# A change to a kernel

A Trainium2 kernel in Tile. Each change is traced through the code before it is run; then its result is given, and at the end why.

## The inputs

From the reference program:

~~~python
D_MODEL = 1024
BATCH = 1
SEQ = 128
DEPTH = 1
DEC_BATCH = 1
DEC_SEQ = 1024
PAST_LEN = 128
GRID_W = 64
N_HEADS_A = 8
DK_A = 64
DV_A = 2 * DK_A
E_A = N_HEADS_A * DV_A
N_HEADS_R = 8
DK_R = 64
DV_R = 2 * DK_R
E_R = N_HEADS_R * DV_R
CHUNK = 128
Q_BLOCK = 128
ROPE_BASE = 10000.0
QA_W = N_HEADS_A * 2 * DK_A
KA_W = N_HEADS_A * 2 * DK_A
VA_W = E_A
ZA_W = E_A
QR_W = N_HEADS_R * DK_R
KR_W = N_HEADS_R * DK_R
VR_W = E_R
ZR_W = E_R
IN_W = QA_W + KA_W + VA_W + ZA_W + QR_W + KR_W + VR_W + ZR_W
IN_SPLITS = (QA_W, QA_W + KA_W, QA_W + KA_W + VA_W, QA_W + KA_W + VA_W + ZA_W,
             QA_W + KA_W + VA_W + ZA_W + QR_W, QA_W + KA_W + VA_W + ZA_W + QR_W + KR_W,
             QA_W + KA_W + VA_W + ZA_W + QR_W + KR_W + VR_W)
DEEPNORM_ALPHA = (2.0 * DEPTH) ** 0.25
DEEPNORM_BETA = (8.0 * DEPTH) ** -0.25
MOD_EPS = 1e-6
LN_EPS = 1e-5
kernel_name = "diff_retention_adaln_prefix_step"
F32 = jnp.float32
_first_inputs = setup_inputs
~~~

The reference program's inputs, by name, type and shape:

~~~text
x_prompt: float32 [1, 128, 1024]
x_sample: float32 [1, 1024, 1024]
cache_attn_k: float32 [1, 1, 128, 8, 128]
cache_attn_v: float32 [1, 1, 128, 8, 128]
state_ret_fwd: float32 [1, 1, 8, 64, 128]
state_ret_bwd: float32 [1, 1, 8, 64, 128]
c: float32 [1, 1024]
c_ctx: float32 [1024]
w_mod: float32 [1, 1024, 3072]
b_mod: float32 [1, 3072]
w_in: float32 [1, 1024, 7168]
lam_params: float32 [1, 4, 64]
subln_g: float32 [1, 128]
ret_decay: float32 [1, 2, 8]
ret_gn_g: float32 [1, 1024]
w_pa: float32 [1, 1024, 1024]
w_pr: float32 [1, 1024, 1024]
w_gate: float32 [1, 1024, 2048]
b_gate: float32 [1, 2048]
w_out: float32 [1, 1024, 1024]
ln_g: float32 [1, 1024]
ln_b: float32 [1, 1024]
~~~

## The kernel

This version passes the check below. Parts that the changes do not touch are left out, as marked.

~~~python
import heapq
import math
from contextlib import ExitStack
import numpy as np
import concourse.bass as bass
import concourse.tile as tile
from concourse import mybir
from concourse._compat import with_exitstack
F32 = mybir.dt.float32
F32R = mybir.dt.float32r
AF = mybir.ActivationFunctionType
ALU = mybir.AluOpType
AX = mybir.AxisListType
PSUM = bass.MemoryType.PSUM
P = 128
D = 1024
KT = D // P
NL = 1024
NT = NL + P
NTILE = NT // P
NH = 8
CW = 384
# ... lines 23 to 31 left out
class Sched:
    LAG = 0.2
    def __init__(self):
        self.t = 0.0
        self.e = {"act": 0.0, "dve": 0.0, "pool": 0.0}
        self.held = {"dve": [], "pool": []}
# ... lines 38 to 41 left out
        self.ready = {}
    def op(self, eng, cost, after=None, port=False):
        s = max(self.e[eng], self.t + self.LAG if after is None else after)
        if port:
            other = "pool" if eng == "dve" else "dve"
            mine, theirs = self.held[eng], self.held[other]
# ... lines 48 to 50 left out
            mine.append((s, s + cost))
# ... lines 52 to 55 left out
        self.e[eng] = s + cost
        return self.e[eng] + self.LAG
    def later(self, at, fn, tag=None):
# ... lines 59 to 61 left out
        if tag is not None:
            self.pend.setdefault(tag, []).append(h)
    @staticmethod
    def call(h):
        if h:
            h.pop()()
    def guard(self, tag, bufs):
        h = self.pend.get(tag, [])
        while len(h) >= bufs:
            self.call(h.pop(0))
# ... lines 72 to 80 left out
    def bank(self, tag):
        tok = [None]
        self.banks.setdefault(tag, []).append(tok)
# ... lines 84 to 92 left out
    def run(self, streams, until):
        live = self.live = list(streams)
        while not until():
            self.due()
            nxt = [self.q[0][0]] if self.q else []
            for g in live:
                r = self.ready.get(g, 0.0)
# ... lines 100 to 102 left out
                if r <= self.t:
                    try:
                        self.ready[g] = next(g)
# ... lines 106 to 108 left out
                nxt.append(r)
# ... lines 110 to 113 left out
def hybrid_step(ctx: ExitStack, tc: tile.TileContext, I: dict, O: dict):
# ... lines 115 to 124 left out
    def act(out, in_, func=AF.Copy, after=None, **kw):
        nc.scalar.activation(out, in_, func, **kw)
        extra = sum(not isinstance(v, (int, float)) for v in kw.values())
        return sch.op("act", 0.06 + out.free_size() / 1200 + 0.09 * extra, after)
    def in_sbuf(*aps):
        return all(a.tensor.space != PSUM for a in aps)
    def v_tt(out, a, b, op, after=None):
        nc.vector.tensor_tensor(out, a, b, op=op)
        return sch.op("dve", 0.07 + out.free_size() / 960, after, in_sbuf(a, b))
    def v_ts(out, a, s1, s2, op0, op1=None, after=None, fast=False):
        kw = {} if op1 is None else {"op1": op1}
        nc.vector.tensor_scalar(out, a, s1, s2, op0=op0, **kw)
        return sch.op("dve", 0.12 + out.free_size() / (1920 if fast else 960), after, in_sbuf(out, a))
    def v_stt(out, a, s, b, op0, op1, after=None, **kw):
        nc.vector.scalar_tensor_tensor(out, a, s, b, op0=op0, op1=op1, **kw)
        return sch.op("dve", 0.12 + a.free_size() / 960, after, in_sbuf(a, b))
    def v_recip(out, a, after=None):
        nc.vector.reciprocal(out, a)
        return sch.op("dve", 0.07 + out.free_size() * 0.00625, after)
    def v_bn(out, a, after=None):
        nc.vector.bn_stats(out, a)
        return sch.op("dve", 0.07 + a.free_size() / 960, after)
    def p_tt(out, a, b, op, after=None):
        nc.gpsimd.tensor_tensor(out, a, b, op=op)
        return sch.op("pool", 0.2 + out.free_size() * (0.17 if op == ALU.pow else 0.00205), after, True)
    def p_ts(out, a, s1, op0, after=None):
        nc.gpsimd.tensor_scalar(out, a, s1, None, op0=op0)
        return sch.op("pool", 0.2 + out.free_size() * 0.0013, after, True)
    def hi_of(out, src, after=None):
        return act(out, src, after=after)
    def lo_of(eng, out, src, hi, after=None):
        return (v_tt if eng == "v" else p_tt)(out, src, hi.bitcast(F32), ALU.subtract, after)
    def rstd_of(out, var, eps, after=None):
        f = p_ts(out, var, eps, ALU.add, after)
        return p_tt(out, out, mhalf[:, 0:out.free_size()], ALU.pow, f)
    def dma(out, in_):
        nc.sync.dma_start(out=out, in_=in_)
# ... lines 162 to 170 left out
    RSd = tc.dram_tile((NH, NTILE, P), F32, name="RSd")
    gated = tc.dram_tile((16, P), F32, name="gated")
    const = ctx.enter_context(tc.tile_pool(name="const", bufs=1))
    big = ctx.enter_context(tc.tile_pool(name="big", bufs=1))
    wp = ctx.enter_context(tc.tile_pool(name="wp", bufs=2))
    pz = ctx.enter_context(tc.tile_pool(name="pz", bufs=1))
    PS = {}
    def psum_pool(es, tag, bufs):
        pool = es.enter_context(tc.tile_pool(name="ps_" + tag, bufs=bufs, space=PSUM, reuse_waits="tile"))
        PS[tag] = (pool, bufs)
        sch.banks.pop(tag, None)
    def room(tag):
        return sch.room(tag, PS[tag][1])
    def psum(tag, shape=(P, 512)):
        return PS[tag][0].tile(list(shape), F32, tag=tag, name=tag), sch.bank(tag)
    def psum_now(tag):
        t, tok = psum(tag)
        tok[0] = 0.0
        return t
    psum_pool(ctx, "dn", 2)
    Y = big.tile([P, 2, KT, NT], F32R, name="Y")
    ident = const.tile([P, P], F32, name="ident")
    ones = const.tile([P, 2], F32, name="ones")
    mhalf = const.tile([P, 16], F32, name="mhalf")
    bg = const.tile([P, 16], F32, name="bg")
    bm = const.tile([P, 24], F32, name="bm")
    subg = const.tile([P, 1], F32, name="subg")
    gng = const.tile([P, NH], F32, name="gng")
    nlam = const.tile([P, 1], F32, name="nlam")
    class Job:
        def __init__(self, kind, srcs, rhs, evac, gate=None, pool2=None, pre=None, need=None):
            self.kind, self.srcs, self.rhs, self.evac = kind, srcs, rhs, evac
            self.gate, self.pool2, self.pre = gate, pool2, pre
            self.raw, self.hi, self.lo = [], [], []
            self.ready = 0.0
            self.need = need
        def load(self):
            for s in self.srcs:
# ... lines 209 to 223 stand in the diff
        def k_step(self, ps, hi, lo, k, cs):
            mm(ps, hi[0][:, k, :], self.rhs(k)[:, 0, cs], k == 0, False)
            mm(ps, hi[0][:, k, :], self.rhs(k)[:, 1, cs], False, False)
            mm(ps, lo[0][:, k, :], self.rhs(k)[:, 0, cs], False, k == KT - 1)
        def run(self):
            yield self.ready
            hi, lo = self.views()
            if self.kind == "W":
                for c in range(NC):
                    cs = slice(c * CW, (c + 1) * CW)
                    yield room("dn")
                    if self.pre is not None:
                        self.pre(c)
                    ps, tok = psum("dn")
                    for k in range(KT):
                        if self.need is not None and c == 0:
                            yield self.need(k)
                        self.k_step(ps[:, :CW], hi, lo, k, cs)
                        if k < KT - 1:
                            yield 0
                    tok[0] = self.evac(c, ps[:, :CW])
                    yield 0
            else:
                for i in range(NTILE):
                    ts = slice(i * P, (i + 1) * P)
                    yield room("dn")
                    ps, tok = psum("dn")
                    for k in range(KT):
                        h, l = hi[k // 4][:, k % 4, :], lo[k // 4][:, k % 4, :]
# ... lines 253 to 260 left out
    def dense(nxt, mark):
# ... lines 262 to 264 left out
        cur.split("v")
# ... lines 266 to 268 left out
        while cur is not None:
            if ahead is not None:
                ahead.split()
# ... lines 272 to 279 left out
    def y_of(k):
        return Y[:, :, k, :]
    def load_decays(dec, kx, lp):
        rd = I["ret_decay"]
        dma(dec[:, 0:16], rd.rearrange("d h -> (d h)").partition_broadcast(P))
        rp = rd.rearrange("d (q two) -> two d q", two=2)
        for r in range(2):
            dst = dec[r * 64:(r + 1) * 64, 16:24].rearrange("p (d q) -> p d q", d=2)
            dma(dst, rp[r].partition_broadcast(64))
            dma(dec[r * 64:(r + 1) * 64, 24:32], rd[r].partition_broadcast(64))
        dma(kx, I["ret_kexp"])
        dma(lp, I["lam_params"].partition_broadcast(P))
    def phase_h(first, load_decays):
        es = ExitStack()
        p0 = es.enter_context(tc.tile_pool(name="p0", bufs=1, reuse_waits="tile"))
        with es:
            xnT = p0.tile([P, KT, NT], F32, name="xnT")
            cond = p0.tile([P, KT, 2], F32, name="cond")
            sc = p0.tile([P, KT, 2], F32, name="sc")
            sh = p0.tile([P, KT, 2], F32, name="sh")
            m1 = p0.tile([P, KT, 2], F32, name="m1")
            def p0x(name):
                return p0.tile([P, D], F32, tag="xt", name=name, bufs=6)
            xt, wm = [], {}
            def load_x(i):
                if i in (6, 7):
                    t = pz.tile([P, NT], F32, tag="o_sb", name="xt", bufs=2)[:, :D]
                elif i == 8:
                    t = wp.tile([P, 1024], F32, tag="raw", name="raw", bufs=3)
                else:
# ... lines 310 to 333 stand in the diff
            act(sc, cond, AF.Tanh, scale=0.5)
            v_stt(sc, sc, 1.0, cond, ALU.add, ALU.mult)
            v_ts(sc, sc, 0.5, None, ALU.mult)
            nrm = {}
            def stats(i):
                st = p0.tile([P, 2, 6], F32, tag="st", name="st", bufs=2)
                for g in range(2):
                    v_bn(st[:, g, :], xt[i][:, g * 512:(g + 1) * 512])
                mv = p0.tile([P, 2], F32, tag="mv", name="mv", bufs=4)
                nc.vector.bn_aggr(mv, st)
                rs = p0.tile([P, 2], F32, tag="rs", name="rs", bufs=4)
                rstd_of(rs[:, 0:1], mv[:, 1:2], MOD_EPS)
                nrm[i] = (mv, rs)
            scb = []
            def cond_rows(r):
                scb.append(p0.tile([P, D], F32, name=f"scb{r}"))
                for g in range(2):
                    ps = psum_now("a")
# ... lines 352 to 382 stand in the diff
                    v_stt(rs[:, 1:2], mv[:, 0:1], -1.0, rs[:, 0:1], ALU.mult, ALU.mult)
                    act(xt[i], xt[i], AF.Identity, scale=rs[:, 0:1], bias=rs[:, 1:2])
                else:
                    v_ts(xt[i], xt[i], mv[:, 0:1], rs[:, 0:1], ALU.subtract, ALU.mult, fast=True)
            by = "vvavavavv"
            stats(0)
            stats(1)
            normalise(0)
            cond_rows(0)
            cond_rows(1)
            for i in range(NTILE):
                if i + 2 < NTILE:
                    stats(i + 2)
                if i + 1 < NTILE:
                    normalise(i + 1)
                for g in range(2):
                    tp = psum_now("tp")
                    for k in range(4):
                        kk = g * 4 + k
# ... lines 402 to 441 stand in the diff
                hi, lo = vw[n]
                for c in range(NC):
# ... lines 444 to 468 stand in the diff
        return last_parts
    def v_job(p, pool2):
        def evac(i, ps):
            hh = pz.tile([P, CW], F32R, tag="goh", name="vh", bufs=2)[:, :256].rearrange("p (h d) -> p h d", h=2)
            ll = pz.tile([P, CW], F32R, tag="gol", name="vl", bufs=2)[:, :256].rearrange("p (h d) -> p h d", h=2)
            p2 = ps.rearrange("p (h d) -> p h d", h=2)
            f = hi_of(hh, p2)
            f = lo_of("v", ll, p2, hh, f)
            if i == NTILE - 1:
                nv = pz.tile([P, CW], F32, tag="gt", name="nv", bufs=2)[:, :256]
                f = max(f, act(nv, ps))
                dma(O["nv"][:, p * 256:(p + 1) * 256], nv)
                done["v", 2 * p] = done["v", 2 * p + 1] = True
            vd = Vd.rearrange("h p s i d -> p s i h d")
            dma(vd[:, 0, 1 + i, 2 * p:2 * p + 2], hh.bitcast(F32))
            dma(vd[:, 1, 1 + i, 2 * p:2 * p + 2], ll.bitcast(F32))
            return f
        return Job("V", [I["w_va"][p, 0], I["w_va"][p, 1]], y_of, evac, pool2=pool2)
    def phase_a():
        es_ps = ExitStack()
        early = es_ps.enter_context(tc.tile_pool(name="early", bufs=1))
# ... lines 490 to 496 left out
        def r_job(nm, p):
            def evac(c, ps):
                cs = slice(c * CW, (c + 1) * CW)
                if nm == "qr":
                    R[nm, p] = P_A["qz"]
                    for e in range(2):
                        rows = slice(e * 64, (e + 1) * 64)
                        f = act(P_A["qz"][rows, e, cs], ps[rows])
# ... lines 505 to 511 left out
            return Job("W", [I["w_" + nm][p]], y_of, evac,
                       gate=lambda: 0.0 if p == 0 or ("core", 2 * p - 1) in done else None)
        def k_parts(dst, hb, lb):
            for m in range(2):
                r, o = slice(m * 64, m * 64 + 64), slice(64 - m * 64, 128 - m * 64)
                dma(dst(r, m), hb[r])
                dma(dst(o, m), lb[r])
        def qk_job(kind, h):
            k = kind == "k"
            st = {}
            def evac(c, ps):
# ... lines 523 to 539 left out
                f3 = p_tt(rt[:, :n], rt[:, :n], sw[:, :n], ALU.add, max(f2, f3))
                def fin():
                    ca = slice(c * CW, (c + 1) * CW)
                    if k:
                        f = hi_of(hh[:, ca], rt)
                        lo_of("p", ll[:, ca], rt, hh[:, ca], f)
                    else:
                        f = act(hh[:, ca], rt, scale=0.125)
                        v_stt(ll[:, ca], rt, 0.125, hh[:, ca].bitcast(F32), ALU.mult, ALU.subtract, f)
# ... lines 549 to 557 left out
            return Job("W", [I["w_ka" if k else "w_qa"][h]], y_of, evac)
        def load_small():
            dma(bg, I["b_gate"])
            dma(subg, I["subln_g"])
            dma(gng, I["ret_gn_g"])
# ... lines 563 to 565 left out
        first = [r_job("qr", 0), r_job("kr", 0)]
        todo.append(qk_job("k", 0))
        last_parts = phase_h(first, lambda: load_decays(dec, kx, lp))
# ... lines 569 to 582 left out
        def decays():
            dma(RE, I["ret_const"][:, 4:6])
            cst = pa.tile([P, 4, P], F32, tag="inn", name="cst", bufs=2)
            dma(cst, I["ret_const"][:, 0:4])
# ... lines 587 to 591 left out
            nc.vector.tensor_reduce(sm, lpr, axis=AX.X, op=ALU.add)
            yield sch.op("dve", 0.2)
            act(sm, sm, AF.Exp)
            tmp = pa.tile([P, NTILE, P], F32, tag="U", name="tmp")
            y, s, s2, acc, yc, ln, big_y = [tmp[:, n, 0:32] for n in range(7)]
            big_y = big_y.bitcast(mybir.dt.uint32)
            yield act(y, dec, AF.Exp, scale=math.log(2.0))
            v_tt(nlam, sm[:, 1:2], sm[:, 0:1], ALU.subtract)
            v_ts(nlam, nlam, LAM_INIT, None, ALU.subtract)
            v_ts(yc, y, 0.5, None, ALU.min)
            v_ts(s, yc, -1.0, 2.0, ALU.mult, ALU.add)
# ... lines 603 to 606 left out
            for n in (13, 11, 9, 7, 5, 3, 1):
                v_tt(acc, acc, s2, ALU.mult)
                v_ts(acc, acc, 1.0 / n, None, ALU.add)
            v_stt(lg, acc, -2.0, s, ALU.mult, ALU.mult)
            v_ts(big_y, y, 0.5, None, ALU.is_gt)
            v_ts(ln, y, -1.0, 1.0, ALU.mult, ALU.add)
# ... lines 613 to 617 left out
            v_ts(kdec, kdec, 0.125, None, ALU.mult)
            act(g128, lg[:, 24:32], AF.Exp, scale=float(P))
            for h in range(NH):
                ef = pz.tile([P, CW], F32, tag="tz", name="ef", bufs=2)
                eb = pa.tile([P, CW], F32, tag="rt", name="eb", bufs=2)
                act(ef[:, :P], cst[:, 0, :], AF.Exp, scale=lg[:, h:h + 1])
                yield act(eb[:, :P], cst[:, 1, :], AF.Exp, scale=lg[:, 8 + h:9 + h])
                v_tt(ef[:, :P], ef[:, :P], cst[:, 2, :], ALU.mult)
                v_tt(eb[:, :P], eb[:, :P], cst[:, 3, :], ALU.mult)
                v_tt(DT[:, h, :], ef[:, :P], eb[:, :P], ALU.add)
        def cache():
            ts = {}
            for n, nm in enumerate(("ck", "cv")):
                ts[nm] = pa.tile([P, NTILE * P], F32, tag=f"KD{n}", name="cache")
                dma(ts[nm][:, :NH * P], I[nm].rearrange("p h c -> p (h c)"))
            yield sch.t + 8.0
            for nm in ("ck", "cv"):
# ... lines 635 to 637 left out
                f = hi_of(hh.bitcast(F32R), t)
# ... lines 639 to 650 left out
        def vr_job(p):
            def evac(i, ps):
                if i == 0:
                    R["vr", p] = pa.tile([P, NTILE, 256], F32, tag="vr", name="vr")
                f = act(R["vr", p][:, i, :], ps)
                if i == NTILE - 1:
                    done["vr", p] = f
                return f
            return Job("V", [I["w_vr"][p, 0], I["w_vr"][p, 1]], y_of, evac, pool2=pw2)
# ... lines 660 to 662 left out
        def load_s0(h):
            if h < NH:
                S0[h] = pa.tile([P, P], F32, tag="s0", name="s0", bufs=2)
                dma(S0[h], I["s0"][h])
        def core():
# ... lines 668 to 670 left out
            for p in range(4):
# ... lines 672 to 674 left out
                for d in range(2):
                    rt_f = act(RT[:, d, :], RE[:, d, :], AF.Exp, scale=lg[:, 16 + d * 4 + p:17 + d * 4 + p])
                KD = [pa.tile([P, NTILE, 2, 64], F32, tag=f"KD{e}", name="KD") for e in range(2)]
                for g0, gn in GR:
# ... lines 679 to 682 left out
                    for e in range(2):
                        for d in range(2):
                            col = d * 8 + 2 * p + e
                            tok[0] = v_ts(KD[e][:, g0:g0 + gn, d, :], tp[:, :gn, e * 64:(e + 1) * 64],
                                          kdec[:, col:col + 1], None, ALU.mult)
                kd_f = tok[0]
                for e in range(2):
                    h = 2 * p + e
                    rows = slice(e * 64, (e + 1) * 64)
                    vs = slice(e * P, (e + 1) * P)
                    QD = pa.tile([P, NL], F32, tag="QD", name="QD")
                    for d in range(2):
                        qd_f = p_tt(QD[d * 64:(d + 1) * 64, :].rearrange("p (c i) -> p c i", i=P),
                                    qr[rows, e, :NL].rearrange("p (c i) -> p c i", i=P),
                                    RT[rows, d:d + 1, :].to_broadcast([64, NCH, P]), ALU.mult, rt_f)
# ... lines 698 to 704 left out
                    for g0, gn in (GR[2], GR[0], GR[1]):
# ... lines 706 to 715 left out
                        else:
                            u_tok.append(tok)
                    s_f = sch.t + 0.35
                    for c in range(NCH - 1):
                        b = NCH - 1 - c
                        fw, bw = (s0[0:64, :], s0[64:128, :]) if c == 0 else (SS[0:64, c, :], SS[64:128, b, :])
                        v_stt(SS[0:64, c + 1, :], fw, g128[0:64, h:h + 1], U[c][0:64], ALU.mult, ALU.add, s_f)
                        s_f = v_stt(SS[64:128, b - 1, :], bw, g128[64:128, h:h + 1], U[b][64:128], ALU.mult, ALU.add)
# ... lines 724 to 726 left out
                    osb = pa.tile([P, NTILE, P], F32, tag="U", name="osb")
                    stt = pa.tile([P, NTILE, 6], F32, tag="stt", name="stt")
                    mv = pa.tile([P, NTILE, 2], F32, tag="mvr", name="mvr")
                    outs, o_tok = {}, []
                    def inner(g0, gn):
# ... lines 732 to 736 left out
                        tok[0] = v_tt(t[:, :gn], ips[:, :gn], DT[:, h:h + 1, :].to_broadcast([P, gn, P]), ALU.mult)
                        return g0, gn, t, tok[0]
                    def outp(g0, gn, t, _):
                        ops, tok = psum("a", (P, 4, P))
                        for i in range(gn):
                            c = g0 + i
                            last = c == NTILE - 1
# ... lines 744 to 751 left out
                        o_tok.append(tok)
                        return f
                    todo = []
                    for g in GR:
                        yield room("a")
                        todo.append(inner(*g))
                        if len(todo) == 2:
                            yield max(todo[0][3], s_f, qd_f)
                            yield room("a")
                            outp(*todo.pop(0))
                    yield todo[0][3]
                    yield room("a")
                    f = outp(*todo.pop(0))
                    rstd = pa.tile([P, NTILE], F32, tag="rstd", name="rstd")
                    f = rstd_of(rstd, mv[:, :, 1], LN_EPS, f)
                    normed = [None]
                    def norm():
                        for c in range(NTILE):
                            normed[0] = v_ts(osb[:, c, :], outs[c], mv[:, c, 0:1], rstd[:, c:c + 1],
# ... lines 771 to 776 left out
                    for g0, gn in GR:
# ... lines 778 to 781 left out
                        tok[0] = act(on[:, g0 * P:(g0 + gn) * P].rearrange("p (c i) -> p c i", i=P), tp[:, :gn],
                                     scale=gng[:, h:h + 1])
# ... lines 784 to 800 left out
        dma(rc, I["rope_c"])
        dma(rsn, I["rope_s"])
# ... lines 803 to 809 left out
    def gate_out(c, ps, o, dst, h):
# ... lines 811 to 816 left out
        f = act(tz, ps, AF.Tanh, scale=0.5)
        if sch.e["dve"] <= f:
            f2 = f3 = v_stt(tz, tz, 1.0, ps, ALU.add, ALU.mult, f)
        else:
            f2, f3 = act(zc, ps), None
        def silu():
            f = f3 or v_stt(tz, tz, 1.0, zc, ALU.add, ALU.mult, f2)
            sch.later(p_tt(tz, tz, o, ALU.mult, f), fin, "tz")
        sch.later(f2, silu, "silu")
        def fin():
            ll = pz.tile([P, CW], F32R, tag="gol", name="gol", bufs=2)
            f = hi_of(hh, tz)
            lo_of("p", ll, tz, hh, f)
            dma(dst[0, h, :, cs], hh.bitcast(F32))
            dma(dst[1, h, :, cs], ll.bitcast(F32))
            if c == NC - 1:
                done["gate_out", h, dst is OAd] = True
        return f2
    def phase_b():
# ... lines 836 to 839 left out
        def load_x(k):
            for s in range(2):
                dma(X[k][:, s, :].bitcast(F32), ORd[s, k])
            done["x", k] = sch.t + 6.0
        def load_k(h):
# ... lines 845 to 848 left out
            else:
                X[h - NH] = t[:, :, :NT]
                if ("gate_out", h - NH, False) in done:
                    load_x(h - NH)
        vseq = [(h, g) for h in range(NH) for g in range(3)]
        def load_v():
            if vseq:
                h, g = vseq.pop(0)
# ... lines 857 to 873 left out
        def softmax_stream():
            n = 0
            yield sch.t + 20.0
            for si, (h, c) in enumerate(seq):
                if c == 0:
                    eps[h] = pb.tile([P, NTILE], F32, tag="eps", name="eps", bufs=3)
# ... lines 880 to 887 left out
                for t in range(2 if lat else 1):
# ... lines 889 to 893 left out
                    def fin(E=E, s=s, w=w, e2=eps[h][:, 2 * c + t:2 * c + t + 1]):
                        r = pb.tile([P, 2], F32, tag="r", name="r", bufs=3)
                        v_recip(r[:, 0:1], s[:, 1:2])
                        v_stt(r[:, 1:2], s[:, 0:1], nlam, r[:, 0:1], ALU.mult, ALU.mult)
# ... lines 898 to 906 left out
                    for m in range(2):
# ... lines 908 to 916 left out
                        def exps(m=m, ps=ps[:, :nb, :kw], tok=tok, f=f, E=E, s=s, nm=nm, fin=fin, nb=nb, kw=kw):
                            tok[0] = act(E[m][:, :nb * kw].rearrange("p (b k) -> p b k", b=nb), ps, AF.Exp, after=f,
                                         bias=nm[:, m:m + 1], accum_out=s[:, m:m + 1])
# ... lines 920 to 924 left out
        def rms(h, o_sb, ms):
            yield lambda: ms[1] if len(ms) == 2 else None
            rs = pb.tile([P, NTILE], F32, tag="rs", name="rs", bufs=2)
            f = v_tt(rs, ms[0], eps[h], ALU.add)
            yield p_tt(rs, rs, mhalf[:, :NTILE], ALU.pow, f)
            yield room("tp")
            tp, tok = psum("tp")
            tpose(tp[0:NTILE, :P], rs)
            rt = pb.tile([NTILE, P], F32, tag="rst", name="rst")
            tok[0] = act(rt, tp[0:NTILE, :P])
            dma(RSd[h], rt)
            rb = []
            for c in range(NC):
                rb.append(pb.tile([P, CW], F32, tag="rec", name="rb", bufs=2))
# ... lines 939 to 948 left out
        def pv_stream():
# ... lines 950 to 953 left out
            for h in range(NH):
                yield lambda: 0.0 if h < 2 or ("gate_out", h - 2, True) in done else None
                o_sb = pz.tile([P, NT], F32, tag="o_sb", name="o_sb", bufs=2)
                ms = [pb.tile([P, NTILE], F32, tag="ms", name="ms", bufs=2)]
                sch.spawn(rms(h, o_sb, ms))
                for c in range(5):
# ... lines 960 to 968 left out
                    tiles = list(range(9)) if lat else [0]
                    groups = [tiles[i:i + 2] for i in range(0, len(tiles), 2)]
                    o = None
                    def pv(g):
                        for kt, hi, lo in g[0]:
                            V, vk = (Vt[h, kt // 3], kt % 3) if lat else (Vt[h, 3], 0)
                            first, last = kt == tiles[0], kt == tiles[-1]
                            mm(o[:, :n], V[:, 0, vk, :], hi, first, False)
                            mm(o[:, :n], V[:, 0, vk, :], lo, False, False)
                            mm(o[:, :n], V[:, 1, vk, :], hi, False, last)
# ... lines 979 to 981 left out
                    for g in groups:
                        yield room("tp")
                        tp, tok = psum("tp", (P, 2, 256))
                        for i, kt in enumerate(g):
                            for q in range(nq):
                                tpose(tp[:, i, q * P:(q + 1) * P], ws[q][:, kt * P:(kt + 1) * P])
                        hi = pb.tile([P, 2, 256], F32R, tag="wTh", name="wTh", bufs=2)
                        lo = pb.tile([P, 2, 256], F32R, tag="wTl", name="wTl", bufs=2)
                        m = len(g)
                        f = hi_of(hi[:, :m, :n], tp[:, :m, :n])
                        def low(lo=lo[:, :m, :n], tp=tp[:, :m, :n], hi=hi[:, :m, :n], f=f, tok=tok):
                            tok[0] = lo_of("v", lo, tp, hi, f)
# ... lines 994 to 1000 left out
                        prev = ([(kt, hi[:, i, :n], lo[:, i, :n]) for i, kt in enumerate(g)], lambda tok=tok: tok[0])
# ... lines 1002 to 1014 left out
                    otok[0] = act(o_sb[:, cs], o[:, :n], scale=subg)
                    def post(sq=sq, c=c, nq=nq, ms=ms, f=otok[0]):
# ... lines 1017 to 1022 left out
                        tok[0] = v_ts(ms[0][:, 2 * c:2 * c + nq], sp[:, 0:2 * nq:2], 1.0, None, ALU.mult)
                        if c == 4:
                            ms.append(tok[0])
# ... lines 1026 to 1028 left out
        def vt_job(h):
            def evac(c, ps):
                t = pz.tile([P, CW], F32, tag="gt", name="vt", bufs=2)
                f = act(t, ps)
                def turn():
# ... lines 1034 to 1040 left out
                    f2 = hi_of(hh, tp[:, :CW])
# ... lines 1042 to 1045 left out
                    def low():
                        tok[0] = lo_of("v", ll, tp[:, :CW], hh, f2)
                        for s, v in enumerate((hh, ll)):
# ... lines 1049 to 1054 left out
            return Job("W", [I["w_vat"][h - LATE_V]], y_of, evac)
        def z_job(h):
            def evac(c, ps):
                return gate_out(c, ps, OS[h][:, c * CW:(c + 1) * CW], OAd, h)
            return Job("W", [I["w_za"][h]], y_of, evac, gate=lambda: done.get(("attn", h)))
        def zr_job(h):
# ... lines 1061 to 1066 left out
            return Job("W", [I["w_zr"][h]], y_of, evac, pre=pre)
        def g_job(j):
            def evac(c, ps):
                t = pz.tile([P, CW], F32, tag="gt", name="gt", bufs=2)
                f = act(t, ps, AF.Tanh, scale=0.5, bias=bg[:, j:j + 1])
                dma(Gd[j, :, c * CW:(c + 1) * CW], t)
                return f
            return Job("W", [I["w_gate"][j]], y_of, evac)
        D_ = {}
        def merge_in(kind, j, c):
            if c == NC:
                j, c = j + 1, 0
            if j == KT:
                kind, j = kind + 1, 0
            if kind == 2 or (kind, j, c) in D_:
# ... lines 1082 to 1084 left out
            dma(g, Gd[8 + j if kind == 0 else j, :, cs])
            if kind == 0:
                D_[kind, j, c] = g
            else:
                m = pz.tile([P, CW], F32, tag="tz", name="tz", bufs=2)
                dma(m, Td[j, :, cs])
                D_[kind, j, c] = g, m
        def pr_job(j):
            def pre(c):
                merge_in(0, j, c)
                if c:
                    dma(Y[:, c - 1, j, :].bitcast(F32), OAd[c - 1, j])
            def evac(c, ps):
                t = D_[0, j, c]
                f = v_stt(t, t, 1.0, ps, ALU.add, ALU.mult)
# ... lines 1100 to 1102 left out
            return Job("W", [I["w_pr"][j]], lambda k: X[k], evac, pre=pre,
                       need=lambda k: lambda: done.get(("x", k)))
        def w_out_load(n):
            if n in (3, 4):
                r = D_["pd"].tile([P, D], F32, tag="y", name="wo", bufs=2)
            else:
                r = wp.tile([P, 1024], F32, tag="raw", name="raw", bufs=3)
            dma(r, I["w_out"][n // 4, n % 4])
            D_["wo", n] = r
        def w_out_split(n):
            g, k2 = divmod(n, 4)
            r3 = D_.pop(("wo", n)).rearrange("p (k c) -> p k c", k=2)
            hs = Y[:, 0, 2 * k2:2 * k2 + 2, g * 512:(g + 1) * 512]
            ls = Y[:, 1, 2 * k2:2 * k2 + 2, g * 512:(g + 1) * 512]
            f = hi_of(hs, r3)
            lo_of("v" if n % 2 else "p", ls, r3, hs, f)
        def pa_job(j):
# ... lines 1120 to 1126 left out
            def evac(c, ps):
                cs = slice(c * CW, (c + 1) * CW)
                tr, tm = D_[1, j, c]
                f = v_stt(tr, tr, 1.0, ps, ALU.add, ALU.mult)
                v_tt(tr, tr, tm, ALU.add)
                f2 = hi_of(X[j][:, 0, cs], tr, sch.e["dve"] + 0.15)
                lo_of("v", X[j][:, 1, cs], tr, X[j][:, 0, cs], f2)
# ... lines 1134 to 1141 left out
            return Job("W", [I["w_pa"][j]], y_of, evac, pre=pre)
        gates = list(range(16))
        zs = list(range(NH))
        zrs = list(range(NH))
        prs = list(range(8))
        pas = list(range(8))
        spare = 2
        late_v = [4, 5, 6, 7]
        def nxt():
            if late_v and len(gates) <= (13,13,11,11,)[-len(late_v)]:
                return vt_job(late_v.pop(0))
            if zs and ("z", zs[0]) in done:
                return z_job(zs.pop(0))
            if len(gates) > 14:
                return g_job(gates.pop(0))
            free = len(gates) - (0 if "B" in done else spare)
            if free > 0 and len(gates) > 2 * len(zrs) + 6:
                return g_job(gates.pop(0))
            if zrs:
                return zr_job(zrs.pop(0))
            if free > 0:
                return g_job(gates.pop(0))
            if zs:
                return z_job(zs.pop(0))
            if gates:
                return g_job(gates.pop(0))
            if prs:
                return pr_job(prs.pop(0))
            if pas:
                return pa_job(pas.pop(0))
# ... lines 1172 to 1174 left out
        kx = es_k.enter_context(tc.tile_pool(name="kx", bufs=1, reuse_waits="tile"))
        es = ExitStack()
        pb = es.enter_context(tc.tile_pool(name="pb", bufs=1, reuse_waits="tile"))
# ... lines 1178 to 1185 left out
        pd = es_d.enter_context(tc.tile_pool(name="pd", bufs=1, reuse_waits="tile"))
# ... lines 1187 to 1191 left out
        def x_loads():
            for k in range(KT):
                if ("x", k) not in done:
                    yield lambda: 0.0 if ("gate_out", k, False) in done else None
                    load_x(k)
                    yield sch.t + 3.6
        def ada_gate():
            yield lambda: 0.0 if ("gate_out", NH - 1, True) in done else None
            yield sch.t + 5.0
            scb = [pz.tile([P, NT], F32, tag="o_sb", name="o_sb", bufs=2) for _ in range(2)]
            junk = pd.tile([P, D], F32, tag="gl", name="junk", bufs=1)
            for r in range(2):
                dma(scb[r][:, :D], I["cond_rows"][r].partition_broadcast(P))
            yield sch.t + 4.0
            for r in range(2):
                f = act(junk, scb[r][:, :D], AF.Tanh, scale=0.5)
                v_stt(scb[r][:, :D], junk, 1.0, scb[r][:, :D], ALU.add, ALU.mult, f)
# ... lines 1209 to 1211 left out
            for j in range(KT + 1):
                if j < KT:
                    ws.append(pd.tile([P, D], F32, tag="y", name="gw", bufs=2))
                    dma(ws[j], I["w_adag"][j])
# ... lines 1216 to 1219 left out
                for r in range(2):
                    v_stt(junk, ws[j], 0.5, scb[r][:, :D], ALU.mult, ALU.mult, accum_out=gc[:, r, j:j + 1])
                    yield sch.t + 2.0
            for r in range(2):
                f = v_tt(gc[:, r, :], gc[:, r, :], bm[:, 16:24], ALU.add)
# ... lines 1225 to 1232 left out
            gl = D_["gl"] = pd.tile([P, D], F32, tag="gl", name="gl", bufs=1)
            dma(gl, gated[0:8].rearrange("t d -> (t d)").partition_broadcast(P))
            for nm in ("ln_g", "ln_b"):
                yield sch.t + 3.0
                t = D_[nm] = pz.tile([P, NT], F32, tag="o_sb", name="o_sb", bufs=2)
                dma(t[:, :D], I[nm].partition_broadcast(P))
        sch.run([x_loads(), ada_gate(), stream], lambda: "D" in done)
# ... lines 1240 to 1242 left out
        lng, lnb = D_["ln_g"][:, :D], D_["ln_b"][:, :D]
        def out_stream():
            T = {}
            WS = [512] * (NTILE - 1) + [256]
            def begin(i):
                sch.guard("y", 2)
                y = pd.tile([P, D], F32, tag="y", name="y", bufs=2)
                xt = wp.tile([P, 1024], F32, tag="raw", name="raw", bufs=3)
                dma(xt, I["x"][i])
                gl = D_["gl"]
                if i == NTILE - 1:
                    gl = wp.tile([P, 1024], F32, tag="raw", name="raw", bufs=3)
                    dma(gl, gated[8:16].rearrange("t d -> (t d)").partition_broadcast(P))
                sm = pz.tile([P, CW], F32R, tag="gol", name="sm", bufs=2).bitcast(F32)
                n = D // WS[i]
                T[i] = y, xt, gl, sm[:, 0:6 * n].rearrange("p (g s) -> p g s", g=n), sm[:, 24:26], sm[:, 26:27], []
            def part(i, c0, w):
                ts, gs = slice(i * P, (i + 1) * P), slice(c0, c0 + w)
                y, xt, gl, st, mv, rs, pcs = T[i]
# ... lines 1262 to 1264 left out
                for k in range(KT):
                    mm(ps, X[k][:, 0, ts], Y[:, 0, k, gs], k == 0, False)
                    mm(ps, X[k][:, 0, ts], Y[:, 1, k, gs], False, False)
                    mm(ps, X[k][:, 1, ts], Y[:, 0, k, gs], False, k == KT - 1)
# ... lines 1269 to 1271 left out
                v_stt(ps, xt[:, gs], ALPHA, ps, ALU.mult, ALU.add)
                n = w // WS[i]
                for q in range(n):
                    f = v_bn(st[:, c0 // WS[i] + q, :], ps[:, q * WS[i]:(q + 1) * WS[i]])
                pcs.append((ps, tok, gs))
                if gs.stop < D:
# ... lines 1278 to 1280 left out
                for ps, tok, gs in pcs:
                    tok[0] = v_stt(y[:, gs], ps, mv[:, 0:1], lng[:, gs], ALU.subtract, ALU.mult)
                def fin():
                    for _, _, gs in pcs:
                        v_stt(y[:, gs], y[:, gs], rs, lnb[:, gs], ALU.mult, ALU.add)
                        dma(O["y"][i, :, gs], y[:, gs])
                sch.later(f, fin, "y")
            order = [(0, 0), (1, 0), (0, 512), (1, 512)] + [(i, g) for i in range(2, NTILE) for g in (0, 512)]
            order = [(i, g, 512) for i, g in order[:-1]] + [(NTILE - 1, 512, 256), (NTILE - 1, 768, 256)]
            for i, g, w in order:
                if g == 0:
                    begin(i)
                yield from part(i, g, w)
# ... lines 1294 to 1299 left out
    with tc.manual_schedule():
        b = phase_b()
        later_jobs = next(b)
        stream = dense(lambda: todo.pop(0) if todo else later_jobs(), "D")
# ... lines 1304 to 1306 left out
def _constants():
    f = np.float32
    n_freq = 16
    inv = (f(ROPE_BASE) ** (-np.arange(n_freq, dtype=f) / f(n_freq))).astype(f)
    n = np.arange(NL)
    ang = np.concatenate([(n // GRID_W).astype(f)[:, None] * inv, (n % GRID_W).astype(f)[:, None] * inv], axis=-1)
    cos, sin = np.cos(ang).astype(f), np.sin(ang).astype(f)
    pair = (np.arange(P) % 64) // 2
    sign = np.where(np.arange(P) % 2 == 0, -1.0, 1.0).astype(f)
    rope_c = np.ascontiguousarray(cos[:, pair].T)
    rope_s = np.ascontiguousarray(sin[:, pair].T * sign[:, None])
    j, i = np.arange(P)[:, None], np.arange(P)[None, :]
    tab = np.zeros((P, 6, P), f)
    tab[:, 0] = np.maximum(i - j, 0)
    tab[:, 1] = np.maximum(j - i, 0)
# ... lines 1322 to 1325 left out
    kexp = np.zeros((P, 16), f)
    kexp[:, :8] = (P - 1 - np.arange(P))[:, None]
    kexp[:, 8:] = np.arange(P)[:, None]
    return {"rope_c": rope_c, "rope_s": rope_s, "ident": np.eye(P, dtype=f), "ret_const": tab, "ret_kexp": kexp}
def _cols(w):
    n = w.shape[1] // P
    return w.reshape(KT, P, n, P).transpose(2, 1, 0, 3).reshape(n, P, KT * P)
def _rows(w, width, per):
    g = w.shape[1] // width
    return w.reshape(KT // per, per, P, g, width).transpose(3, 0, 2, 1, 4).reshape(g, KT // per, P, per * width)
def _col(v):
    return v.reshape(-1, P).T
def _layout(a):
    w_in = a["w_in"][0]
    names = (("qa", 1024), ("ka", 1024), ("va", 1024), ("za", 1024), ("qr", 512), ("kr", 512), ("vr", 1024), ("zr", 1024))
    out, off = {}, 0
    for nm, n in names:
        w = w_in[:, off:off + n]
        off += n
        if nm == "va":
            out["w_vat"] = _cols(w[:, LATE_V * P:])
            w = w[:, :LATE_V * P]
        out["w_" + nm] = _rows(w, 256, 4) if nm in ("va", "vr") else _cols(w)
# ... lines 1349 to 1355 stand in the diff
    out["b_mod"] = _col(a["b_mod"][0])
    out["cond_rows"] = np.stack([a["c"][0], a["c_ctx"]])
    out["ck"] = a["cache_attn_k"][0, 0].transpose(2, 1, 0)
    out["cv"] = a["cache_attn_v"][0, 0]
    out["s0"] = np.concatenate([a["state_ret_fwd"][0, 0], a["state_ret_bwd"][0, 0]], axis=1)
    out["lam_params"] = a["lam_params"][0]
    out["subln_g"] = a["subln_g"][0].reshape(P, 1)
    out["ret_decay"] = a["ret_decay"][0]
    out["ret_gn_g"] = _col(a["ret_gn_g"][0])
    out["w_pa"] = _cols(a["w_pa"][0])
    out["w_pr"] = _cols(a["w_pr"][0])
    out["w_gate"] = _cols(a["w_gate"][0])
    out["b_gate"] = _col(a["b_gate"][0])
    out["w_out"] = _rows(a["w_out"][0], 512, 2)
    out["ln_g"] = a["ln_g"][0]
    out["ln_b"] = a["ln_b"][0]
    out.update(_constants())
    return out
_OUTS = {"y": (NTILE, P, D), "nk": (NH, P, P), "nv": (P, D), "st": (NH, P, P)}
def kernel(**inputs):
    import concourse.bacc as _bacc
# ... lines 1377 to 1381 left out
    for name, a in _layout({k: np.asarray(v) for k, v in inputs.items()}).items():
        a = np.ascontiguousarray(a)
        arrays[f"in_{name}"] = a
        ins[name] = nc.dram_tensor(f"in_{name}", a.shape, _mybir.dt.from_np(a.dtype), kind="ExternalInput").ap()
    for name, shape in _OUTS.items():
        outs[name] = nc.dram_tensor(f"out_{name}", shape, _mybir.dt.float32, kind="ExternalOutput").ap()
# ... lines 1388 to 1390 left out
    y = r["out_y"].reshape(NT, D)
    nk = r["out_nk"].transpose(2, 0, 1).reshape(1, 1, P, NH, P)
    nv = r["out_nv"].reshape(1, 1, P, NH, P)
    st = r["out_st"]
    return (
        np.ascontiguousarray(y[NL:]).reshape(1, P, D),
        np.ascontiguousarray(y[:NL]).reshape(1, NL, D),
        np.ascontiguousarray(nk),
        np.ascontiguousarray(nv),
        np.ascontiguousarray(st[:, :64]).reshape(1, 1, NH, 64, P),
        np.ascontiguousarray(st[:, 64:]).reshape(1, 1, NH, 64, P),
    )
~~~

## The check

Each version is built for the chip and then run in the instruction-level simulator with its race detector on. The run must end, and the outputs must be finite and agree with the reference within bounds. A version can fail by a data race, a semaphore race, a deadlock, NaN or inf, wrong values, a read of memory that it has not written, or a refusal by the build. The simulator fills memory that was never written with NaN and refuses most reads of bytes that still belong to an earlier tile. Tile gives a tile its slot at its first write; tiles of one tag take their slots in the order in which the code first writes them, while other ready work may be reordered; a deadlock over slots is found when the kernel is built.

## Change 1, to the kernel above

~~~diff
--- before.py
+++ after.py
@@ -209,15 +209,16 @@
                 r = wp.tile([P, 1024], F32, tag="raw", name="raw", bufs=3)
                 dma(r, s)
                 self.raw.append(r)
+        def split_hi(self, i=0):
+            self.hi.append((self.pool2 if i else wp).tile([P, 1024], F32R, tag="whi", name="whi"))
+            self.ready = hi_of(self.hi[i], self.raw[i])
+        def split_lo(self, eng="p", i=0):
+            self.lo.append((self.pool2 if i else wp).tile([P, 1024], F32R, tag="wlo", name="wlo"))
+            self.ready = lo_of(eng, self.lo[i], self.raw[i], self.hi[i], self.ready)
         def split(self, eng="p"):
-            for i, r in enumerate(self.raw):
-                pool = self.pool2 if i else wp
-                h = pool.tile([P, 1024], F32R, tag="whi", name="whi")
-                l = pool.tile([P, 1024], F32R, tag="wlo", name="wlo")
-                f = hi_of(h, r)
-                self.ready = lo_of(eng, l, r, h, f)
-                self.hi.append(h)
-                self.lo.append(l)
+            for i in range(len(self.raw)):
+                self.split_hi(i)
+                self.split_lo(eng, i)
         def views(self):
             n = KT if self.kind == "W" else 4
             return [[t.rearrange("p (k c) -> p k c", k=n) for t in x] for x in (self.hi, self.lo)]
@@ -310,24 +311,29 @@
                     t = p0x("xt")
                 dma(t, I["x"][i])
                 xt.append(t)
-            def load_wm(kind, j):
-                t = wm[kind, j] = p0x("wm")
-                dma(t, I["w_" + kind][j])
-            GS = ((2, 4), (4, KT))
+            def load_shift(j):
+                t = wm["shift", j] = p0x("wm")
+                dma(t, I["w_shift"][j])
+            GS = ((0, 4), (0, 2), (2, 6))
             def load_wk(g, k):
                 a, b = GS[g]
                 n = 8 // (b - a)
-                t = p0x("wk") if (g, k) in ((1, 4), (1, 6)) else p0.tile([P, D], F32, tag="wk", name="wk", bufs=3)
+                t = p0x("wk") if k == 6 or g == 1 else p0.tile([P, D], F32, tag="wk", name="wk", bufs=3)
                 t = t.rearrange("p (k c) -> p k c", k=n)
-                dma(t, I["w_scale_k"][k:k + n, :, (a - 2) * P:(b - 2) * P].rearrange("k p c -> p k c"))
+                dma(t, I["w_scale_k" if g else "w_mod01"][k:k + n, :, a * P:b * P].rearrange("k p c -> p k c"))
                 for i in range(n):
                     wm[g, k + i] = t[:, i, :]
+            load_x(0)
             dma(cond, I["cond"])
-            load_x(0)
+            load_x(1)
             dma(ident, I["ident"])
             dma(bm, I["b_mod"])
-            for i in range(1, NTILE):
+            for i in range(2, NTILE):
                 load_x(i)
+                if i in (2, 3, 5):
+                    load_wk(0, {2: 0, 3: 2, 5: 4}[i])
+                if i == 7:
+                    load_wk(0, 6)
             junk = p0.tile([P, D], mybir.dt.bfloat16, name="junk")
             nc.gpsimd.memset(ones, 1.0 / P)
             nc.gpsimd.memset(mhalf, -0.5)
@@ -352,31 +358,30 @@
                     for k in range(4):
                         mm(ps[:, k * P:(k + 1) * P], sc[:, 4 * g + k, r:r + 1].to_broadcast([P, P]), ident, True, True)
                     act(scb[r][:, g * 512:(g + 1) * 512], ps)
-            def by_rows(kind, j):
-                d = m1 if kind == "scale" else sh
+            def by_rows(j):
                 for r in range(2):
-                    v_stt(junk, wm[kind, j], 1.0, scb[r], ALU.mult, ALU.mult, accum_out=d[:, j, r:r + 1])
-                if kind == "scale":
-                    v_ts(d[:, j, :], d[:, j, :], bm[:, 8 + j:9 + j], 1.0, ALU.add, ALU.add)
-                else:
-                    v_ts(d[:, j, :], d[:, j, :], bm[:, j:j + 1], None, ALU.add)
+                    v_stt(junk, wm["shift", j], 1.0, scb[r], ALU.mult, ALU.mult, accum_out=sh[:, j, r:r + 1])
+                v_ts(sh[:, j, :], sh[:, j, :], bm[:, j:j + 1], None, ALU.add)
             scale_ps = {}
             def scale_k(g, k):
                 n = (GS[g][1] - GS[g][0]) * P
                 if k == 0:
-                    scale_ps[g] = psum_now("tp")
+                    scale_ps[g] = psum_now("tp" if g == 2 else "dn")
                 mm(scale_ps[g][0:2, :n], sc[:, k, :], wm[g, k], k == 0, k == KT - 1)
             def scale_cols(g):
-                a, b = GS[g]
+                n = GS[g][1] - GS[g][0]
                 rows = p0.tile([2, 512], F32, tag="rows", name="rows")
-                act(rows[:, :(b - a) * P], scale_ps[g][0:2, :(b - a) * P])
+                act(rows[:, :n * P], scale_ps[g][0:2, :n * P])
                 tp = psum_now("tp")
-                for j in range(b - a):
+                for j in range(n):
                     nc.tensor.transpose(tp[:, 2 * j:2 * j + 2], rows[:, j * P:(j + 1) * P], ident[0:2, 0:2])
                     sch.t += 0.107
-                v_stt(m1[:, a:b, :], tp[:, 0:2 * (b - a)].rearrange("p (j r) -> p j r", r=2), 1.0,
-                      bm[:, 8 + a:8 + b].rearrange("p (j o) -> p j o", o=1).to_broadcast([P, b - a, 2]),
-                      ALU.add, ALU.add)
+                for j0, dst, a, m, one in (((0, m1, 0, 2, 1.0), (2, sh, 0, 2, 0.0)), ((0, m1, 2, 2, 1.0),),
+                                           ((0, m1, 4, 4, 1.0),))[g]:
+                    c0 = 8 + a if one else a
+                    v_stt(dst[:, a:a + m, :], tp[:, 2 * j0:2 * (j0 + m)].rearrange("p (j r) -> p j r", r=2), one,
+                          bm[:, c0:c0 + m].rearrange("p (j o) -> p j o", o=1).to_broadcast([P, m, 2]),
+                          ALU.add, ALU.add)
             def normalise(i):
                 mv, rs = nrm.pop(i)
                 if by[i] == "a":
@@ -402,40 +407,44 @@
                         tpose(tp[:, k * P:(k + 1) * P], xt[i][:, kk * P:(kk + 1) * P])
                     act(xnT[:, g * 4:(g + 1) * 4, i * P:(i + 1) * P],
                         tp.rearrange("p (k c) -> p k c", k=4))
+                if i in (2, 4, 5, 7):
+                    for k in range({2: 0, 4: 2, 5: 4, 7: 6}[i], {2: 2, 4: 4, 5: 6, 7: 8}[i]):
+                        scale_k(0, k)
+                if i == 7:
+                    for n in range(2):
+                        first[n].split_hi()
+                    scale_cols(0)
                 if i == 2:
-                    load_wm("scale", 0)
-                    load_wm("shift", 0)
                     first[0].load()
                     first[1].load()
-                    for k in range(0, KT, 4):
-                        load_wk(0, k)
-                    load_wm("scale", 1)
-                    load_wm("shift", 1)
-            first[0].split()
-            first[1].split()
-            for k in range(KT):
-                scale_k(0, k)
-            load_wm("shift", 2)
-            for k in range(0, KT, 2):
-                load_wk(1, k)
-            load_decays()
-            by_rows("scale", 0)
-            by_rows("shift", 0)
-            later_loads = [("shift", j) for j in range(3, KT)]
+                    load_shift(2)
+                    load_wk(1, 0)
+                    load_wk(1, 4)
+                    load_shift(3)
+                    for k in range(0, KT, 2):
+                        load_wk(2, k)
+            for n in range(2):
+                first[n].split_lo("v")
+            later_loads = list(range(4, KT))
             def mod(j):
                 hf = pz.tile([P, NT], F32, tag="o_sb", name="hf", bufs=2)
                 for r, (a, b) in enumerate(((0, NL), (NL, NT))):
-                    act(hf[:, a:b], xnT[:, j, a:b], AF.Identity, scale=m1[:, j, r:r + 1], bias=sh[:, j, r:r + 1])
+                    if j:
+                        act(hf[:, a:b], xnT[:, j, a:b], AF.Identity, scale=m1[:, j, r:r + 1], bias=sh[:, j, r:r + 1])
+                    else:
+                        v_ts(hf[:, a:b], xnT[:, j, a:b], m1[:, j, r:r + 1], sh[:, j, r:r + 1], ALU.mult, ALU.add,
+                             fast=True)
                 hi_of(Y[:, 0, j, :], hf)
-                lo_of("p" if j < KT - 1 else "v", Y[:, 1, j, :], hf, Y[:, 0, j, :])
-                if j + 2 < KT:
-                    by_rows("shift", j + 2)
-                    if later_loads:
-                        load_wm(*later_loads.pop(0))
-            by_rows("scale", 1)
-            by_rows("shift", 1)
+                if j == 0:
+                    by_rows(2)
+                lo_of("v", Y[:, 1, j, :], hf, Y[:, 0, j, :])
+                if 0 < j < KT - 2:
+                    by_rows(j + 2)
+                if later_loads:
+                    load_shift(later_loads.pop(0))
+                    if not later_loads:
+                        load_decays()
             mod(0)
-            scale_cols(0)
             acc = [[psum_now(("dn", "dn", "a", "a", "a", "a")[3 * n + c]) for c in range(NC)] for n in range(2)]
             vw = [j.views() for j in first]
             def k_part(n, k, part):
@@ -444,25 +453,26 @@
                     ps, cs = acc[n][c][:, :CW], slice(c * CW, (c + 1) * CW)
                     if part == 0:
                         mm(ps, hi[0][:, k, :], Y[:, 0, k, cs], k == 0, False)
+                    elif part == 1:
                         mm(ps, lo[0][:, k, :], Y[:, 0, k, cs], False, False)
                     else:
                         mm(ps, hi[0][:, k, :], Y[:, 1, k, cs], False, k == KT - 1)
             for k in range(KT - 2):
                 mod(k + 1)
-                for part in range(2):
+                for part in range(3):
                     for n in range(2):
                         k_part(n, k, part)
-                if k < 3:
-                    for q in range(3 * k, min(3 * k + 3, KT)):
-                        scale_k(1, q)
-                if k == 2:
-                    scale_cols(1)
+                    if part == 0 and k < 3:
+                        for q in range(KT) if k == 0 else range(4 * k - 4, 4 * k):
+                            scale_k(min(k + 1, 2), q)
+                if k in (0, 2):
+                    scale_cols(1 if k == 0 else 2)
                 if k == 2:
                     next(stream)
             mod(KT - 1)
         def last_parts(n):
             for k in (KT - 2, KT - 1):
-                for part in range(2):
+                for part in range(3):
                     k_part(n, k, part)
             for c in range(NC):
                 first[n].evac(c, acc[n][c][:, :CW])
@@ -1349,7 +1359,7 @@
     out["x"] = np.concatenate([a["x_sample"][0], a["x_prompt"][0]], axis=0).reshape(NTILE, P, D)
     out["cond"] = np.stack([a["c"][0], a["c_ctx"]]).reshape(2, KT, P).transpose(2, 1, 0)
     wm = a["w_mod"][0]
-    out["w_scale"] = wm[:, D:D + 2 * P].T.reshape(2, P, D)
+    out["w_mod01"] = np.concatenate([wm[:, D:D + 2 * P], wm[:, :2 * P]], axis=1).reshape(8, P, 4 * P)
     out["w_scale_k"] = wm[:, D + 2 * P:2 * D].reshape(8, P, D - 2 * P)
     out["w_shift"] = wm[:, :D].T.reshape(8, P, D)
     out["w_adag"] = wm[:, 2 * D:].T.reshape(8, P, D)
~~~

### Trace

1. The hunks, in order.
 - `Job.split` becomes `split_hi` and `split_lo`: tags `whi`, `wlo`, and `self.ready`.
 - Loads: `load_shift`, `GS` with three groups, `load_wk` on tags `wk` (bufs 3) and `xt` (bufs 6), and `wk` loads interleaved with the x loads.
 - `by_rows` handles shift only. `scale_k` picks PSUM tag `tp` for g == 2 and `dn` otherwise. `scale_cols` writes `m1` and `sh`.
 - Tile loop: `scale_k(0, ...)` at i = 2, 4, 5, 7; `scale_cols(0)` at 7; new loads at i = 2; `split_lo("v")` after the loop.
 - `mod`, `k_part` and the k loop: three parts, with `scale_k(1)` and `scale_k(2)` inside.
 - Layout: `w_mod01` replaces `w_scale`.

2. `split_hi` and `split_lo`. For `first[n]` the job is kind W with one source, so i = 0 only. `split_hi` appends `hi[0]` and sets `ready`; `split_lo("v")` reads `hi[0]` and `raw[0]`, written by `load()` at i = 2, before the split at i = 7. In `split`, `self.ready` passed as `after` is the finish time of `hi_of`, as before. Closed.

3. Layout and shapes. The concatenation has 256 scale columns, then 256 shift columns, over 1024 rows, reshaped to (8, 128, 512).
 - Group 0 is (0, 4): n = 2, a tile of 2 × 512 = 1024 columns, slice 0:512.
 - Group 1 is (0, 2): n = 4, 4 × 256, slice 0:256 of `w_scale_k`, which is scale columns j = 2, 3.
 - Group 2 is (2, 6): slice 256:768, which is j = 4 to 7.
 
 `scale_cols(0)` puts transposes 0, 1 into `m1[0:2]` with bias 8:10 and plus 1.0, and transposes 2, 3 into `sh[0:2]` with bias 0:2 and plus 0.0. Group 1 goes to `m1[2:4]`, bias 10:12; group 2 to `m1[4:8]`, bias 12:16. The values match.

4. Who writes each `wm` key before it is read? Group 0 loads k = 0, 2, 4 on `wk` and k = 6 on `xt`, so keys 0 to 7 exist. Group 1 loads 0 and 4, n = 4. Group 2 loads 0, 2, 4, 6. Shifts 2 and 3 load at i = 2; shifts 4, 5, 6, 7 load in `mod(0)` to `mod(3)`. `by_rows(2)` is in `mod(0)`, and `by_rows(j + 2)` runs in `mod(1)` to `mod(5)`, giving 3 to 7. `by_rows(4)` in `mod(2)` follows the load in `mod(0)`. All keys are present.

5. Can the `xt` slots stall? `xt[0]` to `xt[5]` fill six. `load_wk(0, 6)` is the seventh and is issued in the load loop at i = 7, ahead of the transposes of `xt[0]`. Its DMA waits on nc.sync for those transposes. They need x0, x1, cond, ident and bm, all ahead of it on sync; only x8 and later loads are behind it. No reader of `xt[0]` needs x8. The old code likewise put `shift` 1, the tenth `xt` tile, ahead of the transposes of `xt[3]`, so such order builds.

6. Later tiles. Shift 2, wk(1,0), wk(1,4) and shift 3 follow `xt[1]` to `xt[4]`. wk(2,0), (2,2), (2,4) follow wk(0,0), (0,2), (0,4), read at i = 2, 4, 5. wk(2,6) follows `xt[5]`, read at i = 5. Nothing those readers need lies behind them on sync. Shift 4 follows wk(0,6), read at i = 7; shift 5 follows shift 2, read in `mod(0)`; shifts 6 and 7 follow wk(1,0) and wk(1,4), read at k = 0, while they are loaded in `mod(2)` and `mod(3)`. That holds provided the k = 0 reads can run.

7. PSUM tag `dn`: `psum_pool(ctx, "dn", 2)`, each tile (P, 512) fp32, which is 2 KiB, one bank. Writers in code order:
 - `scale_ps[0]`, first written at i = 2, read by `act(rows...)` in `scale_cols(0)` at i = 7, then free.
 - `acc`: `("dn", "dn", "a", "a", "a", "a")[3 * n + c]` with NC = 1152 / 384 = 3. `acc[0][0]` and `acc[0][1]` take `dn`; the other four take `a`.
 - `scale_ps[1]`, from `psum_now("tp" if g == 2 else "dn")`, so `dn`.

8. When is `scale_ps[1]` first written? In the loop at k = 0, `mod(1)` runs, then part 0: `k_part(0, 0, 0)` writes `acc[0][0]`, `acc[0][1]` and `acc[0][2]` with `k == 0` starting each group, and `k_part(1, 0, 0)` writes the other three. Then `if part == 0 and k < 3` calls `scale_k(min(k + 1, 2), q)` for q = 0 to 7, which is g = 1. So at this write both `dn` slots hold `acc[0][0]` and `acc[0][1]`.

9. Is one of them released in time? Their last matmul is in `last_parts(0)`, at k = KT - 1, part 2, and their last read is `first[0].evac(c, acc[0][c][:, :CW])`, both coded after the whole loop. Reversing the order does not help, since tiles of one tag are first written in code order: `scale_ps[1]` comes third after both accumulators.

10. Could the accumulators finish without it? `scale_cols(1)` reads `scale_ps[1]` and writes `m1[2:4]`. `mod(2)` reads `m1[:, 2, ...]` to make Y for k = 2, and `k_part(0, 2, ...)` and every later step up to `last_parts` need Y. So `scale_ps[1]` needs the release of an accumulator, which needs Y for k = 2, which needs `scale_ps[1]`. The cycle is closed by data alone, apart from the TensorE queue, where `scale_k(1, 0)` also sits ahead of the remaining accumulating matmuls.

11. Could the pool be larger at this point? The printed pool has 2 slots. The Trainium skill's PSUM page gives 8 banks per partition: `dn` 2, the four live `a` accumulators 4, and `tp` at least 2 for `scale_ps[2]` beside the `tp` in `scale_cols(2)`, which makes 8. No third `dn` bank is left.

12. Remaining places. `scale_ps[2]` on `tp` is written at k = 1 and 2 and read at the end of k = 2, before `mod(4)` at k = 3. `load_decays()` now falls in `mod(3)`, still before `next(stream)`. `k_part` splits into parts 0, 1, 2, with stop still on the `Y[:, 1]` matmul at part 2, k = 7. These hold.

13. Weighing. The one fault is certain on every schedule: three tiles of tag `dn` live in two slots, the third feeding what must run before the first two can be released. A deadlock over slots shows when the kernel is built, before any value can be compared. The forecast is a deadlock.

Verdict before the run: it deadlocks (chance of passing: 5 in 100).

### Result

The version deadlocked.

~~~text
DeadlockException: Deadlock detected!
Tile dn_445 (needed by I-446, InstMatmult from kernel.py::121) is waiting for a slot of tag 'dn' (without tag= or offset=, a tile's tag is its name) of pool 'ps_dn' (bufs=2); all of that tag's slots are held by dn_423, dn_424.
Tile wm_513 (needed by I-514, InstDMACopy from kernel.py::161) is waiting for a slot of tag 'xt' of pool 'p0' (bufs=6); all of that tag's slots are held by wk_265, wk_267, wk_277, wm_421, wm_437, wm_480.
If the tiles on a line above must be live at the same time, raise bufs= for their tag or give some of them another tag.
  line 1398, in kernel: with _tile.TileContext(nc) as tc:
~~~

## Trying a fix

Steps 8 to 10 found it: `dn_445` is `scale_ps[1]`, and `dn_423`, `dn_424` are `acc[0][0]`, `acc[0][1]`. The `xt` line likely follows, since `wk_265` and `wk_267` await that product. Group 1 needs a bank outside `dn`; `tp` already serves group 2 afterwards.

~~~diff
--- before.py
+++ after.py
@@ -367,5 +367,5 @@
                 n = (GS[g][1] - GS[g][0]) * P
                 if k == 0:
-                    scale_ps[g] = psum_now("tp" if g == 2 else "dn")
+                    scale_ps[g] = psum_now("tp" if g else "dn")
                 mm(scale_ps[g][0:2, :n], sc[:, k, :], wm[g, k], k == 0, k == KT - 1)
             def scale_cols(g):
~~~

Group 0 leaves `dn` before the accumulators take it. Group 1 now writes a `tp` tile at k = 0, and `scale_cols(1)` copies it out before group 2 starts. The risk is the left-out count of `tp`: two tiles must live together in `scale_cols`, as the old code already required. The `wk` tiles of group 1 then free their `xt` slots for shifts 6 and 7. A hidden later fault remains possible but none is visible. Chance of passing: 90 in 100.

The patched version passed the check.

The run confirms that the build ends and the check passes, in the simulator and not on a chip; it does not isolate the `xt` line. The patch cures the fault, giving up group 1's place in `dn`. "Group 1 needs a bank outside `dn`" is too strict: computed and read out before `acc` is first written, group 1 could stay on `dn`, as group 0 does; no run here tried that. "for shifts 6 and 7" is not shown: in the build that deadlocked wm_480 held a slot, and shift 7 waited. "two tiles must live together" is false: `act(rows...)` reads first.

## Why change 1 failed

The rule behind the message is that a tile waits while all slots of its tag are held, so the release it waits for may not itself wait for that tile. Before the change `scale_ps[g] = psum_now("tp")` kept both scale groups off `dn`, so no scale tile waited for an accumulator. The patch restores that for group 1; change 1 already had group 2 on `tp`, and group 0 is read before `acc` exists.

On a chip. The build stops while the instructions are being ordered, so no program exists and nothing reaches a chip.

The trace in hindsight. Steps 8 to 10 decided it, and they hold.

Step 6 is false in "shifts 6 and 7 follow wk(1,0) and wk(1,4)". By id order the holders are three `wk` tiles and shifts 4, 5 and 6. So shift 6 already had a slot while wk(1,0) and wk(1,4) held theirs, likely the slot that shift 3 left. Step 5 also lists bm among what the transposes of `xt[0]` need, but the code reads `bm` first in `scale_cols(0)`; its conclusion stands without it.

Step 11 rests on left-out lines for the bank counts of `a` and `tp`. Its reason for a second `tp` bank is false: `act(rows...)` is the last reader of `scale_ps[2]` and comes before the transposes that write the `tp` of `scale_cols(2)`, so the two need not be live together. The patched version shows that the `xt` order of steps 5 and 6 builds once group 1 is off `dn`.

To carry over. When a change adds a tile to a tag or moves its first write, list which tiles of that tag hold slots at that write. If they hold all of them, check whether the release it needs waits for the new tile, through data or through an engine's queue.
